# A change to a kernel

A Trainium2 kernel in raw Bass for eight cores. Each change is traced through the code before it is run; then its result is given, and at the end why.

## The inputs

From the reference program:

~~~python
D_MODEL = 1024
BATCH = 8
SEQ = 2048
DEPTH = 2
CHUNK = 64
Q_BLOCK = 128
N_BRANCH = 3
BRANCH_WIDTH = D_MODEL // 2
ATT_HEADS = 4
ATT_QK_DIM = BRANCH_WIDTH // (2 * ATT_HEADS)
ATT_V_DIM = 2 * ATT_QK_DIM
ATT_QK_WIDTH = ATT_HEADS * 2 * ATT_QK_DIM
POOL_GROUPS = 4
POOL_WINDOWS = (2, 4, 8, 16)
POOL_GROUP_DIM = BRANCH_WIDTH // POOL_GROUPS
SGU_GROUPS = 4
SGU_BLOCK = 128
SGU_GROUP_DIM = BRANCH_WIDTH // SGU_GROUPS
IN_SPLIT_SIZES = (ATT_QK_WIDTH, ATT_QK_WIDTH, BRANCH_WIDTH, BRANCH_WIDTH,
                  BRANCH_WIDTH, BRANCH_WIDTH,
                  BRANCH_WIDTH, BRANCH_WIDTH, BRANCH_WIDTH)
IN_WIDTH = sum(IN_SPLIT_SIZES)
NORM_EPS = 1e-6
def setup_inputs(seed: int = 0) -> dict:
    key = jax.random.key(seed)
    ks = jax.random.split(key, 24)
    n = jax.random.normal
    L, D, W = DEPTH, D_MODEL, BRANCH_WIDTH
    return {
        "x": n(ks[0], (BATCH, SEQ, D), jnp.float32),
        "pre_norm_g": 1.0 + 0.05 * n(ks[1], (L, D), jnp.float32),
        "post_norm_g": 1.0 + 0.05 * n(ks[2], (L, D), jnp.float32),
        "w_in": n(ks[3], (L, D, IN_WIDTH), jnp.float32) * D ** -0.5,
        "lambda_q1": 0.1 * n(ks[4], (L, ATT_QK_DIM), jnp.float32),
        "lambda_k1": 0.1 * n(ks[5], (L, ATT_QK_DIM), jnp.float32),
        "lambda_q2": 0.1 * n(ks[6], (L, ATT_QK_DIM), jnp.float32),
        "lambda_k2": 0.1 * n(ks[7], (L, ATT_QK_DIM), jnp.float32),
        "attn_subln_g": 1.0 + 0.05 * n(ks[8], (L, ATT_V_DIM), jnp.float32),
        "pool_w": n(ks[9], (L, POOL_GROUPS, POOL_GROUP_DIM, POOL_GROUP_DIM), jnp.float32) * POOL_GROUP_DIM ** -0.5,
        "pool_b": 0.02 * n(ks[10], (L, POOL_GROUPS, POOL_GROUP_DIM), jnp.float32),
        "pool_scale": 1.0 + 0.1 * n(ks[11], (L, W), jnp.float32),
        "sgu_ln_g": 1.0 + 0.05 * n(ks[12], (L, W), jnp.float32),
        "sgu_ln_b": 0.02 * n(ks[13], (L, W), jnp.float32),
        "sgu_w": n(ks[14], (L, SGU_GROUPS, SGU_BLOCK, SGU_BLOCK), jnp.float32) * SGU_BLOCK ** -0.5,
        "sgu_b": 1.0 + 0.05 * n(ks[15], (L, SGU_GROUPS, SGU_BLOCK), jnp.float32),
        "w_branch": n(ks[16], (L, N_BRANCH, W, D), jnp.float32) * W ** -0.5,
        "w_merge": n(ks[17], (L, D, N_BRANCH * D), jnp.float32) * D ** -0.5,
        "b_merge": 0.02 * n(ks[18], (L, N_BRANCH * D), jnp.float32),
        "w_out": n(ks[19], (L, D, D), jnp.float32) * D ** -0.5,
    }
~~~

## The kernel

This version passes the check below.

~~~python
import math
import numpy as np
import concourse.bass as bass
import concourse.mybir as mybir
from concourse.bass_utils import run_bass_kernel_spmd
F32 = mybir.dt.float32
BF16 = mybir.dt.bfloat16
AF = mybir.ActivationFunctionType
ALU = mybir.AluOpType
L = 2
T = 2048
D = 1024
NT = 16
EPS = 1e-6
NS = 3
SLOT = 4608
NPP = 33
NP = 16 + 1040
WIN_OFF = {"V": (0, 512), "GA": (512, 512), "QK0": (1024, 256), "QK1": (1280, 256), "QK2": (1536, 256),
           "QK3": (1792, 256), "GB": (2048, 512), "PIN": (2560, 512), "GC": (3072, 512), "SU": (3584, 512),
           "SV": (4096, 512)}
BLOCKS = []
for _l in range(L):
    for _k in ("V", "GA", "QK0", "QK1", "QK2", "QK3", "PIN", "GB", "SV", "GC", "SU"):
        BLOCKS.append((_l, _k))
    for _hf in range(2):
        for _c in range(8):
            BLOCKS.append((_l, f"C{_hf}_{_c}"))
        BLOCKS.append((_l, f"WO{_hf}_0"))
        BLOCKS.append((_l, f"WO{_hf}_1"))
BLOCK_NO = {b: i for i, b in enumerate(BLOCKS)}
ITEMS = [(h, qb, kt, kt - 4 * qb) for h in range(4) for qb in range(4) for kt in range(4 * qb + 4)]
NI = len(ITEMS) // 4
POOL_UNITS = [(g, hp) for g in (3, 2, 1, 0) for hp in range(2)]
FIRST_QK = [(0, 0), (0, 4), (0, 1), (0, 5)]
LATER_QK = [(h, u) for h in range(4) for u in (0, 4, 1, 5, 2, 6, 3, 7) if (h, u) not in FIRST_QK]
BLOCK_END = [g for g, (h, qb, kt, r) in enumerate(ITEMS) if r == 3]
BACKGROUND = [[] for _ in ITEMS]
for _n, _hu in enumerate(LATER_QK):
    BACKGROUND[5 * _n].append(("QK",) + _hu)
for _n, _g in enumerate(BLOCK_END[:-1]):
    BACKGROUND[_g + 8].append(("TE", _n // 4, _n % 4))
def o_place(j, m):
    a = 2 * j + m
    return 4 + a // 3, (a % 3) * 130
class Banks:
    def __init__(self):
        self.n = [0] * 8
        self.at = {}
    def take(self, key, b):
        self.n[b] += 1
        self.at[key] = (b, self.n[b])
        return self.n[b]
class Mem:
    pass
def build():
    nc = bass.Bass("TRN2", target_bir_lowering=False)
    M = Mem()
    def din(name, shape):
        return nc.dram_tensor(name, shape, F32, kind="ExternalInput").ap()
    M.x_d = din("x", [T, D])
    M.w_in_d = din("w_in_p", [L, 128, 8, 4608])
    M.w_c_d = din("w_c", [L, 8, 128, SLOT])
    M.w_out_d = din("w_out_p", [L, 128, 8, 1024])
    M.pool_w_d = din("pool_w_p", [L, 128, 4, 128])
    M.sgu_w_d = din("sgu_wT", [L, 128, 4, 128])
    M.vec_pp_d = din("vec_pp", [128, L * NPP])
    M.pre_g_d = din("pre_g_rep", [128, L, 1024])
    M.post_g_d = din("post_g_rep", [128, L, 1024])
    M.ln_g_d = din("ln_g_rep", [128, L, 512])
    M.ln_b_d = din("ln_b_rep", [128, L, 512])
    M.sgu_b_d = din("sgu_b_rep", [128, L, 512])
    M.lam_d = din("lam_rep", [128, L, 4, 64])
    M.ident_d = din("ident", [128, 128])
    M.rcnt_d = din("rcnt", [128, 4, 16])
    M.mask_a_d = din("mask_a", [128, 128])
    M.mask_b_d = din("mask_b", [128, 64])
    M.y_d = nc.dram_tensor("y", [T, D], F32, kind="ExternalOutput").ap()
    sb = nc.alloc_sbuf_tensor
    M.X = sb("X", [128, NT, D], F32)
    M.HT = sb("HT", [128, 8, T], BF16)
    M.YA = sb("YA", [128, 4, T], BF16)
    M.RING = sb("RING", [128, NS, SLOT], BF16)
    M.GREP = sb("GREP", [128, D], F32)
    M.IDENT = sb("IDENT", [128, 128], BF16)
    M.VPP = sb("VPP", [128, L * NPP], F32)
    M.PW = sb("PW", [128, 4, 128], BF16)
    M.SW = sb("SW", [128, 4, 128], BF16)
    M.RCNT = sb("RCNT", [128, 4, 16], F32)
    M.ST = sb("ST", [128, 64], F32)
    M.ST2 = sb("ST2", [128, 64], F32)
    M.JL = sb("JL", [128, 2, 64], F32)
    M.MA = sb("MA", [128, 128], BF16)
    M.MB = sb("MB", [128, 64], BF16)
    M.NHALF = sb("NHALF", [128, 16], F32)
    M.OR = sb("OR", [128, 2, 4], F32)
    M.OSS = sb("OSS", [128, 4], F32)
    M.RS = sb("RS", [128, 4, 2], F32)
    M.PS = nc.alloc_psum_tensor("PS", [128, 8, 512], F32)
    tmp = nc.sbuf_tensor
    with tmp("LAMV", [128, 4, 64], F32) as M.LAMV, tmp("VA", [128, NT, 4, 130], BF16) as M.VA, \
            tmp("OS", [128, 4, 2, 130], F32) as M.OS, tmp("OUN", [128, 4, 128], F32) as M.OUN, \
            tmp("T1", [128, 4, 128], F32) as M.T1:
        with tmp("PTB", [128, 3, 2, 512], BF16) as M.PTB, tmp("QK", [128, 2, 2, T], BF16) as M.QK:
            pass
        with tmp("XS", [128, 2, D], BF16) as M.XS, tmp("JA", [128, D], BF16) as M.JA:
            pass
    with tmp("YB", [128, 4, T], BF16) as M.YB, tmp("YC", [128, 4, T], BF16) as M.YC:
        with tmp("PIN", [128, 2, NP], F32) as M.PIN, tmp("WA", [128, NP], F32) as M.WA, \
                tmp("WB", [128, NP], F32) as M.WB, tmp("PL", [128, 2, 1024], BF16) as M.PL, \
                tmp("T16", [128, 16], F32) as M.T16, tmp("TMPB", [128, 2, 512], BF16) as M.TMPB, \
                tmp("ONB", [128, 2, 4, 128], BF16) as M.ONB:
            pass
        with tmp("LNG", [128, 3, 512], F32) as M.LNG, tmp("GV", [128, NT, 512], BF16) as M.GV, \
                tmp("TMPC", [128, 2, 512], BF16) as M.TMPC, tmp("VN", [128, 512], F32) as M.VN, \
                tmp("VNB", [128, 2, 512], BF16) as M.VNB, tmp("BST", [128, NT, 6], F32) as M.BST, \
                tmp("MV", [128, NT, 2], F32) as M.MV:
            pass
        with tmp("MG", [128, 8, 1024], BF16) as M.MG, tmp("GT", [128, 3, 512], BF16) as M.GT, \
                tmp("M0", [128, 512], F32) as M.M0, tmp("M1", [128, 512], F32) as M.M1, \
                tmp("OT", [128, 2, 512], F32) as M.OT, tmp("JC", [128, 512], BF16) as M.JC:
            pass
    sem = nc.alloc_semaphore
    S = Mem()
    S.vpp, S.rcnt, S.ident, S.mask = sem("vpp_in"), sem("rcnt_in"), sem("ident_in"), sem("mask_in")
    S.x = [sem(f"x_in{g}") for g in range(4)]
    S.ring = [sem(f"ring_in{s}") for s in range(NS)]
    S.grep, S.pw, S.sw, S.lamv = sem("grep_in"), sem("pw_in"), sem("sw_in"), sem("lamv_in")
    S.lng = [sem(f"lng_in{j}") for j in range(3)]
    S.out = sem("y_out")
    S.full = [sem(f"bank_full{b}") for b in range(8)]
    S.drained = [sem(f"bank_drained{b}") for b in range(8)]
    S.lam_exp, S.ss, S.sq = sem("lam_exp"), sem("x_squares"), sem("x_roots")
    S.ssq, S.vn, S.pss, S.psq = sem("sgu_roots"), sem("sgu_scaled"), sem("out_squares"), sem("out_roots")
    S.const, S.lam, S.zero, S.rstd, S.xs = sem("consts_done"), sem("lam_done"), sem("zeros_done"), sem("rstd_done"), sem("xs_done")
    S.dve, S.oss, S.onb, S.pl = sem("dve_step"), sem("o_squares"), sem("onb_done"), sem("pooled")
    S.mv, S.lnc, S.vnb, S.yc = sem("sgu_stats"), sem("sgu_coefs"), sem("vnb_done"), sem("yc_mixed")
    S.pssum, S.xd, S.swz = sem("out_sums"), sem("x_upper_done"), sem("sw_masked")
    S.nhalf, S.oms, S.orstd = sem("minus_half_set"), sem("o_mean_squares"), sem("o_rstd")
    S.yb, S.ycp, S.m0, S.mg, S.xp = sem("yb_done"), sem("yc_gated"), sem("m0_done"), sem("mg_done"), sem("x_lower_done")
    B = Banks()
    last_use = {}
    pe_program(nc, M, S, B, last_use)
    act_program(nc, M, S, B)
    dve_program(nc, M, S, B)
    pool_program(nc, M, S, B, last_use)
    sp_program(nc, M, S, B)
    return nc
def ring_slot(l, kind):
    i = BLOCK_NO[(l, kind)]
    return i % NS, 16 * (i // NS + 1)
def pe_program(nc, M, S, B, last_use):
    pe = nc.tensor
    PS, HT, RING = M.PS, M.HT, M.RING
    seen = {}
    def filled(ins, key):
        b, n = B.at[key]
        ins.then_inc(S.full[b], 1)
    def open_bank(key, b):
        n = B.take(key, b)
        if n > 1:
            pe.wait_ge(S.drained[b], n - 1)
    def wait_drained(key):
        b, n = B.at[key]
        if seen.get(b, 0) < n:
            pe.wait_ge(S.drained[b], n)
            seen[b] = n
    def weights(l, kind):
        s, n = ring_slot(l, kind)
        pe.wait_ge(S.ring[s], n)
        return RING[:, s, :]
    def proj_fm(W, col0, tb, key, b):
        open_bank(key, b)
        for k in range(8):
            ins = pe.matmul(out=PS[:, b, :], lhsT=W[:, k, col0:col0 + 128], rhs=HT[:, k, tb * 512:(tb + 1) * 512],
                            start=(k == 0), stop=(k == 7))
        filled(ins, key)
    def proj_tm(W, t, key, b):
        open_bank(key, b)
        for k in range(8):
            ins = pe.matmul(out=PS[:, b, :], lhsT=HT[:, k, t * 128:(t + 1) * 128], rhs=W[:, k, :],
                            start=(k == 0), stop=(k == 7))
        filled(ins, key)
    def k8(W, n):
        return W[:, 0:8 * n].rearrange("p (k n) -> p k n", k=8)
    pe.wait_ge(S.ident, 16)
    pe.wait_ge(S.mask, 32)
    for l in range(L):
        Wv = None
        def v_tile(t):
            wait_drained(("TR", l, 4 * (t // 4) + 3))
            proj_tm(Wv, t, ("V", l, t), 2 + t % 4)
        for g in range(4):
            for t in range(4 * g, 4 * g + 4):
                pb = 6 + t % 2
                PT = PS[:, pb, :].bitcast(BF16).rearrange("p (k n) -> p k n", k=8)
                pe.wait_ge(S.xs, 16 * l + t + 1)
                open_bank(("TR", l, t), pb)
                for k in range(8):
                    ins = pe.transpose(out=PT[:, k, :], in_=M.XS[:, t % 2, k * 128:(k + 1) * 128], identity=M.IDENT[:])
                filled(ins, ("TR", l, t))
            if g == 1:
                Wv = k8(weights(l, "V"), 512)
            if g >= 1:
                for t in range(4 * g - 4, 4 * g):
                    v_tile(t)
        for t in range(12, 16):
            v_tile(t)
        last_use[(l, "V")] = ("V", l, 15)
        W = k8(weights(l, "GA"), 512)
        for c in range(4):
            for tb in range(4):
                proj_fm(W, c * 128, tb, ("GA", l, c, tb), 4 + tb)
        last_use[(l, "GA")] = ("GA", l, 3, 3)
        holder = {}
        def qk_matmul(h, u, k, b):
            if h not in holder:
                holder[h] = k8(weights(l, f"QK{h}"), 256)
            key = ("QK", l, h, u)
            if k == 0:
                open_bank(key, b)
            col0, tb = (u // 4) * 128, u % 4
            ins = pe.matmul(out=PS[:, b, :], lhsT=holder[h][:, k, col0:col0 + 128],
                            rhs=HT[:, k, tb * 512:(tb + 1) * 512], start=(k == 0), stop=(k == 7))
            if k == 7:
                filled(ins, key)
            if u == 7 and k == 7:
                last_use[(l, f"QK{h}")] = key
        def qk_unit(h, u, b):
            for k in range(8):
                qk_matmul(h, u, k, b)
        def te_unit(h, qb):
            n = 4 * h + qb
            key = ("TE", l, h, qb)
            pe.wait_ge(S.onb, 16 * l + n + 1)
            open_bank(key, 7)
            for j in range(4):
                ins = pe.transpose(out=PS[:, 7, :].bitcast(BF16)[:, j * 128:(j + 1) * 128], in_=M.ONB[:, n % 2, j, :],
                                   identity=M.IDENT[:])
            filled(ins, key)
        def scores(g):
            h, qb, kt, r = ITEMS[g]
            c0 = 128 * max(r, 0)
            b0 = 2 * (g % 2)
            wait_drained(("QK", l, h, 4 + kt // 4))
            wait_drained(("QK", l, h, qb))
            if g < 2:
                pe.wait_ge(S.drained[b0], B.n[b0])
            open_bank(("S", l, g), b0 + 1)
            for m in range(2):
                rows = slice(64 * m, 64 * m + 64)
                ins = pe.matmul(out=PS[:, b0 + m, c0:512], lhsT=M.QK[rows, h % 2, 1, kt * 128:(kt + 1) * 128],
                                rhs=M.QK[rows, h % 2, 0, qb * 512 + c0:(qb + 1) * 512],
                                start=True, stop=(r < 0), skip_group_check=True)
            if r >= 0:
                for m in range(2):
                    rows = slice(64 * m, 64 * m + 64)
                    ins = pe.matmul(out=PS[:, b0 + m, c0:c0 + 64], lhsT=M.MA[rows, :], rhs=M.MB[rows, :],
                                    start=False, stop=True, skip_group_check=True)
            filled(ins, ("S", l, g))
        def weighted(g):
            h, qb, kt, r = ITEMS[g]
            wait_drained(("S", l, g))
            for j in range(max(r, 0), 4):
                for m in range(2):
                    b, c = o_place(j, m)
                    first = kt == 0 and c == 0
                    if first:
                        open_bank(("O", l, h, qb, b), b)
                    ins = pe.matmul(out=PS[:, b, c:c + 130], lhsT=M.PTB[:, g % 3, m, j * 128:(j + 1) * 128],
                                    rhs=M.VA[:, kt, h, 0:130], start=first, stop=(r == j), skip_group_check=True)
                    if (r, j, m) in ((1, 1, 0), (2, 2, 1), (3, 3, 1)):
                        filled(ins, ("O", l, h, qb, b))
        for n, (h, u) in enumerate(FIRST_QK):
            qk_unit(h, u, 4 + n)
        for t in range(12, 16):
            wait_drained(("V", l, t))
        pe.wait_ge(S.zero, l + 1)
        scores(0)
        scores(1)
        for g in range(len(ITEMS)):
            if g + 2 < len(ITEMS):
                scores(g + 2)
            weighted(g)
            for kind, h, n in BACKGROUND[g]:
                if kind == "QK":
                    qk_unit(h, n, 7)
                else:
                    te_unit(h, n)
        Wp = k8(weights(l, "PIN"), 512)
        Wg = k8(weights(l, "GB"), 512)
        pe.wait_ge(S.pw, 16 * (l + 1))
        def pool_mm(ui, rr):
            g, hp = POOL_UNITS[ui]
            pe.wait_ge(S.pl, 8 * l + ui + 1)
            for j in range(2):
                b = (rr + j) % 8
                key = ("PM", l, ui, j)
                open_bank(key, b)
                ins = pe.matmul(out=PS[:, b, :], lhsT=M.PW[:, g, :], rhs=M.PL[:, hp, j * 512:(j + 1) * 512],
                                start=True, stop=True)
                filled(ins, key)
        rr = 0
        for ui, (g, hp) in enumerate(POOL_UNITS):
            for j in range(2):
                proj_fm(Wp, g * 128, 2 * hp + j, ("PIN", l, ui, j), rr % 8)
                rr += 1
            for j in range(2):
                proj_fm(Wg, g * 128, 2 * hp + j, ("GB", l, ui, j), rr % 8)
                rr += 1
            if ui == 0:
                te_unit(3, 3)
            if ui > 0:
                pool_mm(ui - 1, rr)
                rr += 2
        pool_mm(7, rr)
        last_use[(l, "PIN")] = ("PIN", l, 7, 1)
        last_use[(l, "GB")] = ("GB", l, 7, 1)
        W = k8(weights(l, "SV"), 512)
        for t in range(NT):
            proj_tm(W, t, ("SV", l, t), t % 8)
        last_use[(l, "SV")] = ("SV", l, 15)
        Wc = k8(weights(l, "GC"), 512)
        Wu = k8(weights(l, "SU"), 512)
        def gc_su(u):
            tb, c = (u % 16) // 4, u % 4
            if u < 16:
                proj_fm(Wc, c * 128, tb, ("GC", l, u), 4 + u % 4)
            else:
                proj_fm(Wu, c * 128, tb, ("SU", l, u - 16), 4 + u % 4)
        for u in range(8):
            gc_su(u)
        pe.wait_ge(S.sw, 16 * (l + 1))
        pe.wait_ge(S.swz, l + 1)
        u = 8
        for t in range(NT):
            pe.wait_ge(S.vnb, 16 * l + t + 1)
            open_bank(("MX", l, t), t % 4)
            for g in range(4):
                ins = pe.matmul(out=PS[:, t % 4, g * 128:(g + 1) * 128], lhsT=M.VNB[:, t % 2, g * 128:(g + 1) * 128],
                                rhs=M.SW[:, g, :], start=True, stop=True, skip_group_check=True)
            filled(ins, ("MX", l, t))
            for _ in range(2):
                if u < 32:
                    gc_su(u)
                    u += 1
        last_use[(l, "GC")] = ("GC", l, 15)
        last_use[(l, "SU")] = ("SU", l, 15)
        pe.wait_ge(S.yb, 16 * (l + 1))
        pe.wait_ge(S.ycp, 16 * (l + 1))
        pe.wait_ge(S.yc, 16 * (l + 1))
        wait_drained(("TE", l, 3, 3))
        Ys = (M.YA, M.YB, M.YC)
        rr = 0
        for hf in range(2):
            for c in range(8):
                W = weights(l, f"C{hf}_{c}")
                for tbl in range(2):
                    tb = 2 * hf + tbl
                    for n in range(3):
                        b = rr % 8
                        rr += 1
                        key = ("G", l, hf, c, tbl, n)
                        open_bank(key, b)
                        for k in range(8):
                            ins = pe.matmul(out=PS[:, b, :], lhsT=W[:, (n * 8 + k) * 128:(n * 8 + k + 1) * 128],
                                            rhs=HT[:, k, tb * 512:(tb + 1) * 512], start=(k == 0), stop=(k == 7))
                        filled(ins, key)
                    for n in range(3):
                        b = rr % 8
                        rr += 1
                        key = ("BR", l, hf, c, tbl, n)
                        open_bank(key, b)
                        for k in range(4):
                            o = 3072 + (n * 4 + k) * 128
                            ins = pe.matmul(out=PS[:, b, :], lhsT=W[:, o:o + 128],
                                            rhs=Ys[n][:, k, tb * 512:(tb + 1) * 512], start=(k == 0), stop=(k == 3))
                        filled(ins, key)
                last_use[(l, f"C{hf}_{c}")] = ("BR", l, hf, c, 1, 2)
            Wo = [k8(weights(l, f"WO{hf}_{hc}"), 512) for hc in range(2)]
            for tl in range(8):
                t = hf * 8 + tl
                pe.wait_ge(S.mg, 32 * l + 16 * hf + 15 + tl // 4)
                for hc in range(2):
                    b = rr % 8
                    rr += 1
                    key = ("WO", l, t, hc)
                    open_bank(key, b)
                    for k in range(8):
                        ins = pe.matmul(out=PS[:, b, :], lhsT=M.MG[:, k, tl * 128:(tl + 1) * 128], rhs=Wo[hc][:, k, :],
                                        start=(k == 0), stop=(k == 7))
                    filled(ins, key)
            last_use[(l, f"WO{hf}_0")] = ("WO", l, hf * 8 + 7, 0)
            last_use[(l, f"WO{hf}_1")] = ("WO", l, hf * 8 + 7, 1)
def act_program(nc, M, S, B):
    act = nc.scalar
    PS = M.PS
    def wait_full(key):
        b, n = B.at[key]
        act.wait_ge(S.full[b], n)
        return b
    def drain(ins, b):
        ins.then_inc(S.drained[b], 1)
    def pp(l, j):
        return M.VPP[:, l * NPP + j:l * NPP + j + 1]
    act.dma_start(out=M.GREP[:], in_=M.pre_g_d[:, 0, :]).then_inc(S.grep, 16)
    act.dma_start(out=M.LAMV[:], in_=M.lam_d[:, 0]).then_inc(S.lamv, 16)
    act.wait_ge(S.vpp, 16)
    for l in range(L):
        act.wait_ge(S.lam, 4 * l + 2)
        act.activation(out=M.ST[:, 2:4], in_=M.ST[:, 0:2], func=AF.Exp).then_inc(S.lam_exp, 1)
        def stats(g):
            for t in range(4 * g, 4 * g + 4):
                if l == 0:
                    act.wait_ge(S.x[t // 4], 64)
                else:
                    act.wait_ge(S.xp, 16 * (l - 1) + t + 1)
                    act.wait_ge(S.xd, 16 * (l - 1) + t + 1)
                if t > 4 * g:
                    act.wait_ge(S.ss, 16 * l + t)
                act.activation(out=M.JA[:], in_=M.X[:, t, :], func=AF.Square,
                               accum_out=M.ST2[:, 16 + t:17 + t]).then_inc(S.ss, 1)
            act.wait_ge(S.ss, 16 * l + 4 * g + 4)
            act.activation(out=M.ST2[:, 32 + 4 * g:36 + 4 * g], in_=M.ST2[:, 16 + 4 * g:20 + 4 * g],
                           func=AF.Sqrt, scale=1.0 / D, bias=EPS).then_inc(S.sq, 1)
        stats(0)
        for g in range(4):
            if g + 1 < 4:
                stats(g + 1)
            for t in range(4 * g, 4 * g + 4):
                b = wait_full(("TR", l, t))
                PT = PS[:, b, :].bitcast(BF16).rearrange("p (k n) -> p k n", k=8)
                drain(act.copy(out=M.HT[:, :, t * 128:(t + 1) * 128], in_=PT), b)
        for c in range(4):
            for tb in range(4):
                b = wait_full(("GA", l, c, tb))
                drain(act.activation(out=M.YA[:, c, tb * 512:(tb + 1) * 512], in_=PS[:, b, :], func=AF.Silu), b)
        for g, (h, qb, kt, r) in enumerate(ITEMS):
            c0 = 128 * max(r, 0)
            b = wait_full(("S", l, g))
            drain(act.activation(out=M.PTB[:, g % 3, :, c0:512], in_=PS[:, b - 1:b + 1, c0:512], func=AF.Exp,
                                 scale=0.125), b)
        act.wait_ge(S.const, 2 * l + 2)
        def pm_out(ui):
            g, hp = POOL_UNITS[ui]
            for j in range(2):
                p = 2 * ui + j
                b = wait_full(("PM", l, ui, j))
                if p >= 2:
                    act.wait_ge(S.yb, 16 * l + p - 1)
                drain(act.activation(out=M.TMPB[:, j, :], in_=PS[:, b, :], func=AF.Identity, scale=pp(l, 28 + g),
                                     bias=M.ST[:, 10 + g:11 + g]), b)
        for ui, (g, hp) in enumerate(POOL_UNITS):
            for j in range(2):
                c0 = 16 + 16 * hp + j * 512
                b = wait_full(("PIN", l, ui, j))
                if ui >= 2:
                    act.wait_ge(S.pl, 8 * l + ui - 1)
                ins = act.copy(out=M.PIN[:, hp, c0:c0 + 512], in_=PS[:, b, :])
                if hp == 0 and j == 1:
                    if ui >= 1:
                        act.wait_ge(S.pl, 8 * l + ui)
                    ins = act.copy(out=M.PIN[:, 1, 16:32], in_=PS[:, b, 496:512])
                drain(ins, b)
            for j in range(2):
                tb = 2 * hp + j
                b = wait_full(("GB", l, ui, j))
                drain(act.activation(out=M.YB[:, g, tb * 512:(tb + 1) * 512], in_=PS[:, b, :], func=AF.Silu), b)
            if ui > 0:
                pm_out(ui - 1)
        pm_out(7)
        act.wait_ge(S.yb, 16 * (l + 1))
        for t in range(NT):
            b = wait_full(("SV", l, t))
            drain(act.activation(out=M.GV[:, t, :], in_=PS[:, b, :], func=AF.Gelu), b)
        def gc_su(u):
            if u < 16:
                tb, c = u // 4, u % 4
                b = wait_full(("GC", l, u))
                drain(act.activation(out=M.YC[:, c, tb * 512:(tb + 1) * 512], in_=PS[:, b, :], func=AF.Silu), b)
            else:
                s = u - 16
                b = wait_full(("SU", l, s))
                if s >= 2:
                    act.wait_ge(S.ycp, 16 * l + s - 1)
                drain(act.activation(out=M.TMPC[:, s % 2, :], in_=PS[:, b, :], func=AF.Gelu), b)
        def norm(t):
            if t > 0:
                act.wait_ge(S.vnb, 16 * l + t)
            act.activation(out=M.VN[:], in_=M.GV[:, t, :], func=AF.Identity, scale=M.ST2[:, t:t + 1],
                           bias=M.ST2[:, 16 + t:17 + t]).then_inc(S.vn, 1)
        for u in range(8):
            gc_su(u)
        act.wait_ge(S.mv, 16 * (l + 1))
        act.activation(out=M.ST2[:, 32:48], in_=M.MV[:, :, 1], func=AF.Sqrt, scale=1.0, bias=EPS).then_inc(S.ssq, 1)
        act.wait_ge(S.lnc, 2 * (l + 1))
        norm(0)
        u = 8
        for t in range(NT):
            if t + 1 < NT:
                norm(t + 1)
            for _ in range(2):
                if u < 32:
                    gc_su(u)
                    u += 1
        before = None
        for hf in range(2):
            for c in range(8):
                for tbl in range(2):
                    for n in range(3):
                        b = wait_full(("G", l, hf, c, tbl, n))
                        if before is not None:
                            pb, pn = B.at[("BR", l) + before + (n,)]
                            act.wait_ge(S.drained[pb], pn)
                        drain(act.activation(out=M.GT[:, n, :], in_=PS[:, b, :], func=AF.Sigmoid, bias=pp(l, n * 8 + c)), b)
                    before = (hf, c, tbl)
            for tl in range(8):
                t = hf * 8 + tl
                for hc in range(2):
                    b = wait_full(("WO", l, t, hc))
                    if hc == 1:
                        act.wait_ge(S.pss, 32 * l + 2 * t + 1)
                    act.activation(out=M.JC[:], in_=PS[:, b, :], func=AF.Square,
                                   accum_out=M.ST[:, 16 + 2 * t + hc:17 + 2 * t + hc]).then_inc(S.pss, 1)
                act.wait_ge(S.pssum, 16 * l + t + 1)
                act.activation(out=M.ST2[:, 16 + t:17 + t], in_=M.ST2[:, t:t + 1], func=AF.Sqrt, scale=1.0 / D,
                               bias=EPS).then_inc(S.psq, 1)
def dve_program(nc, M, S, B):
    dve = nc.vector
    PS, ST, ST2 = M.PS, M.ST, M.ST2
    steps = [0]
    def wait_full(key):
        b, n = B.at[key]
        dve.wait_ge(S.full[b], n)
        return b
    def wait_drained(key):
        b, n = B.at[key]
        dve.wait_ge(S.drained[b], n)
    def drain(ins, b):
        ins.then_inc(S.drained[b], 1)
    def step(ins):
        ins.then_inc(S.dve, 1)
        steps[0] += 1
    def stepped():
        dve.wait_ge(S.dve, steps[0])
    def pp(l, j, n=1):
        return M.VPP[:, l * NPP + j:l * NPP + j + n]
    dve.wait_ge(S.vpp, 16)
    for l in range(L):
        lam_init = 0.8 - 0.6 * math.exp(-0.3 * l)
        if l > 0:
            dve.wait_ge(S.xp, 16 * l)
            dve.wait_ge(S.xd, 16 * l)
        dve.tensor_scalar(out=ST[:, 9:10], in0=pp(l, 32), scalar1=(1.0 - lam_init), scalar2=None,
                          op0=ALU.mult).then_inc(S.const, 1)
        dve.tensor_tensor(out=ST[:, 10:14], in0=pp(l, 24, 4), in1=pp(l, 28, 4), op=ALU.mult).then_inc(S.const, 1)
        dve.wait_ge(S.lamv, 16 * (l + 1))
        for j in range(2):
            dve.scalar_tensor_tensor(out=M.JL[:, j, :], in0=M.LAMV[:, 2 * j, :], scalar=1.0, in1=M.LAMV[:, 2 * j + 1, :],
                                     op0=ALU.mult, op1=ALU.mult, accum_out=ST[:, j:j + 1]).then_inc(S.lam, 1)
        dve.wait_ge(S.lam_exp, l + 1)
        dve.tensor_tensor(out=ST[:, 4:5], in0=ST[:, 3:4], in1=ST[:, 2:3], op=ALU.subtract).then_inc(S.lam, 1)
        dve.wait_ge(S.lam, 4 * l + 3)
        dve.tensor_scalar(out=ST[:, 8:9], in0=ST[:, 4:5], scalar1=-lam_init, scalar2=None, op0=ALU.add).then_inc(S.lam, 1)
        dve.memset(M.VA[:, :, :, 128:130], 1.0).then_inc(S.zero, 1)
        def recip(g):
            dve.wait_ge(S.sq, 4 * l + g + 1)
            dve.reciprocal(out=ST2[:, 48 + 4 * g:52 + 4 * g], in_=ST2[:, 32 + 4 * g:36 + 4 * g]).then_inc(S.rstd, 1)
        def v_out(t):
            b = wait_full(("V", l, t))
            drain(dve.tensor_copy(out=M.VA[:, t, :, 0:128], in_=PS[:, b, :].rearrange("p (h d) -> p h d", h=4)), b)
        recip(0)
        dve.wait_ge(S.grep, 16 * (2 * l + 1))
        for g in range(4):
            dve.wait_ge(S.rstd, 4 * l + g + 1)
            for t in range(4 * g, 4 * g + 4):
                if t >= 2:
                    wait_full(("TR", l, t - 2))
                dve.scalar_tensor_tensor(out=M.XS[:, t % 2, :], in0=M.X[:, t, :], scalar=ST2[:, 48 + t:49 + t],
                                         in1=M.GREP[:], op0=ALU.mult, op1=ALU.mult).then_inc(S.xs, 1)
            if g + 1 < 4:
                recip(g + 1)
            if g >= 1:
                for t in range(4 * g - 4, 4 * g):
                    v_out(t)
        for t in range(12, 16):
            v_out(t)
        def qk_out(h, u):
            b = wait_full(("QK", l, h, u))
            cs = slice((u % 4) * 512, (u % 4 + 1) * 512)
            drain(dve.tensor_copy(out=M.QK[:, h % 2, u // 4, cs], in_=PS[:, b, :]), b)
        def te_out(h, qb):
            b = wait_full(("TE", l, h, qb))
            ya = M.YA[:, h, qb * 512:(qb + 1) * 512]
            drain(dve.scalar_tensor_tensor(out=ya, in0=PS[:, b, :].bitcast(BF16)[:, 0:512], scalar=ST[:, 9:10], in1=ya,
                                           op0=ALU.mult, op1=ALU.mult), b)
        def o_out(h, qb, b, n):
            wait_full(("O", l, h, qb, b))
            a = 3 * (b - 4)
            drain(dve.tensor_copy(out=M.OS.rearrange("p j m c -> p (j m c)")[:, a * 130:(a + n) * 130],
                                  in_=PS[:, b, 0:n * 130]), b)
        def combine(h, qb):
            for b in range(4, 7):
                wait_drained(("O", l, h, qb, b))
            step(dve.reciprocal(out=M.RS[:], in_=M.OS[:, :, :, 128]))
            stepped()
            step(dve.tensor_scalar(out=M.RS[:, :, 1], in0=M.RS[:, :, 1], scalar1=ST[:, 8:9], scalar2=None, op0=ALU.mult))
            step(dve.tensor_tensor(out=M.OUN[:], in0=M.OS[:, :, 0, 0:128],
                                   in1=M.RS[:, :, 0].unsqueeze(2).to_broadcast([128, 4, 128]), op=ALU.mult))
            stepped()
            step(dve.tensor_tensor(out=M.T1[:], in0=M.OS[:, :, 1, 0:128],
                                   in1=M.RS[:, :, 1].unsqueeze(2).to_broadcast([128, 4, 128]), op=ALU.mult))
            stepped()
            step(dve.tensor_tensor(out=M.OUN[:], in0=M.OUN[:], in1=M.T1[:], op=ALU.add))
            stepped()
            step(dve.tensor_tensor(out=M.T1[:], in0=M.OUN[:], in1=M.OUN[:], op=ALU.mult))
            stepped()
            dve.tensor_reduce(out=M.OSS[:], in_=M.T1[:], op=ALU.add, axis=mybir.AxisListType.X).then_inc(S.oss, 1)
        def onb(h, qb):
            n = 4 * h + qb
            dve.wait_ge(S.orstd, 16 * l + n + 1)
            if n >= 2:
                wait_full(("TE", l, (n - 2) // 4, (n - 2) % 4))
            dve.tensor_tensor(out=M.ONB[:, n % 2, :, :], in0=M.OUN[:],
                              in1=M.OR[:, 1, :].unsqueeze(2).to_broadcast([128, 4, 128]), op=ALU.mult).then_inc(S.onb, 1)
        for h, u in FIRST_QK:
            qk_out(h, u)
        for tb in range(4):
            wait_drained(("GA", l, 3, tb))
        dve.wait_ge(S.lam, 4 * l + 4)
        due = None
        for g, (h, qb, kt, r) in enumerate(ITEMS):
            if r in (1, 2, 3):
                o_out(h, qb, r + 3, 2 if r == 3 else 3)
            if r == 3:
                combine(h, qb)
                due = (g + 3, h, qb)
            if due and g == due[0]:
                onb(*due[1:])
                due = None
            for kind, hh, n in BACKGROUND[g]:
                if kind == "QK":
                    qk_out(hh, n)
                else:
                    te_out(hh, n)
        onb(3, 3)
        dve.memset(M.PIN[:, :, 0:16], 0.0)
        dve.memset(M.WA[:, 0:16], 0.0)
        step(dve.memset(M.WB[:, 0:16], 0.0))
        dve.wait_ge(S.rcnt, 16)
        for ui, (g, hp) in enumerate(POOL_UNITS):
            h0 = 16 * hp
            n = 1024 + h0
            w = 2 ** (g + 1)
            P = M.PIN[:, hp, :]
            wait_drained(("PIN", l, ui, 0))
            wait_drained(("PIN", l, ui, 1))
            src = P
            sh, bi = 1, 0
            while sh < w:
                dst = (M.WA, M.WB)[bi % 2]
                stepped()
                step(dve.tensor_tensor(out=dst[:, 16:16 + n], in0=src[:, 16:16 + n], in1=src[:, 16 - sh:16 - sh + n],
                                       op=ALU.add))
                src = dst
                sh *= 2
                bi += 1
            d0 = 16 + h0
            stepped()
            if ui >= 2:
                wait_full(("PM", l, ui - 2, 1))
            ins = dve.scalar_tensor_tensor(out=M.PL[:, hp, :], in0=src[:, d0:d0 + 1024], scalar=1.0 / w,
                                           in1=P[:, d0:d0 + 1024], op0=ALU.mult, op1=ALU.subtract)
            if hp == 0:
                step(ins)
                step(dve.tensor_tensor(out=M.T16[:], in0=src[:, 16:32], in1=M.RCNT[:, g, :], op=ALU.mult))
                stepped()
                ins = dve.tensor_tensor(out=M.PL[:, 0, 0:16], in0=M.T16[:], in1=P[:, 16:32], op=ALU.subtract)
            ins.then_inc(S.pl, 1)
            if ui == 0:
                te_out(3, 3)
        dve.wait_ge(S.sw, 16 * (l + 1))
        dve.memset(M.SW[64:128, :, 0:64], 0.0).then_inc(S.swz, 1)
        for t in range(NT):
            wait_drained(("SV", l, t))
            step(dve.bn_stats(out=M.BST[:, t, :], in_=M.GV[:, t, :]))
            stepped()
            dve.bn_aggr(out=M.MV[:, t, :], in_=M.BST[:, t, :]).then_inc(S.mv, 1)
        dve.wait_ge(S.ssq, l + 1)
        dve.reciprocal(out=ST2[:, 0:16], in_=ST2[:, 32:48]).then_inc(S.lnc, 1)
        dve.wait_ge(S.lnc, 2 * l + 1)
        dve.scalar_tensor_tensor(out=ST2[:, 16:32], in0=M.MV[:, :, 0], scalar=-1.0, in1=ST2[:, 0:16],
                                 op0=ALU.mult, op1=ALU.mult).then_inc(S.lnc, 1)
        for j in range(3):
            dve.wait_ge(S.lng[j], 16 * (l + 1))
        def norm(t):
            dve.wait_ge(S.vn, 16 * l + t + 1)
            step(dve.tensor_tensor(out=M.VN[:], in0=M.VN[:], in1=M.LNG[:, 0, :], op=ALU.mult))
            if t >= 2:
                wait_full(("MX", l, t - 2))
            stepped()
            dve.tensor_tensor(out=M.VNB[:, t % 2, :], in0=M.VN[:], in1=M.LNG[:, 1, :], op=ALU.add).then_inc(S.vnb, 1)
        norm(0)
        for t in range(NT):
            tb = t // 4
            if t + 1 < NT:
                norm(t + 1)
            b = wait_full(("MX", l, t))
            key = ("MX", l, t)
            drain(dve.tensor_tensor(out=M.GV[:, t, :], in0=PS[:, b, :], in1=M.LNG[:, 2, :], op=ALU.add), b)
            wait_drained(key)
            wait_drained(("GC", l, 4 * tb + 3))
            gated = [s for s in range(4 * tb, 4 * tb + 4) if 4 + s // 2 < t]
            if gated:
                dve.wait_ge(S.ycp, 16 * l + gated[-1] + 1)
            yc = M.YC[:, :, t * 128:(t + 1) * 128]
            dve.tensor_tensor(out=yc, in0=yc, in1=M.GV[:, t, :].rearrange("p (g i) -> p g i", g=4),
                              op=ALU.mult).then_inc(S.yc, 1)
        it = 0
        for hf in range(2):
            for c in range(8):
                for tbl in range(2):
                    done = 32 * l + it
                    for n in range(3):
                        wait_drained(("G", l, hf, c, tbl, n))
                        b = wait_full(("BR", l, hf, c, tbl, n))
                        if n < 2:
                            if done > 0:
                                dve.wait_ge(S.mg, done)
                        else:
                            dve.wait_ge(S.m0, done + 1)
                        drain(dve.tensor_tensor(out=(M.M0, M.M1, M.M1)[n][:], in0=PS[:, b, :], in1=M.GT[:, n, :],
                                                op=ALU.mult), b)
                    it += 1
            dve.wait_ge(S.grep, 16 * (2 * l + 2))
            for tl in range(8):
                t = hf * 8 + tl
                dve.wait_ge(S.pss, 32 * l + 2 * t + 2)
                dve.tensor_tensor(out=ST2[:, t:t + 1], in0=ST[:, 16 + 2 * t:17 + 2 * t], in1=ST[:, 17 + 2 * t:18 + 2 * t],
                                  op=ALU.add).then_inc(S.pssum, 1)
                dve.wait_ge(S.psq, 16 * l + t + 1)
                step(dve.reciprocal(out=ST2[:, 32 + t:33 + t], in_=ST2[:, 16 + t:17 + t]))
                stepped()
                for hc in range(2):
                    b = wait_full(("WO", l, t, hc))
                    if hc == 0 and 16 * l + t > 0:
                        dve.wait_ge(S.xp, 16 * l + t)
                    if hc == 1 and 16 * l + t > 0:
                        dve.wait_ge(S.xd, 16 * l + t)
                    drain(dve.scalar_tensor_tensor(out=M.OT[:, hc, :], in0=PS[:, b, :], scalar=ST2[:, 32 + t:33 + t],
                                                   in1=M.GREP[:, hc * 512:(hc + 1) * 512], op0=ALU.mult, op1=ALU.mult), b)
                wait_drained(("WO", l, t, 1))
                dve.tensor_tensor(out=M.X[:, t, 512:1024], in0=M.X[:, t, 512:1024], in1=M.OT[:, 1, :],
                                  op=ALU.add).then_inc(S.xd, 1)
def pool_program(nc, M, S, B, last_use):
    pool = nc.gpsimd
    nxt = [0]
    def wait_drained(key):
        b, n = B.at[key]
        pool.wait_ge(S.drained[b], n)
    def load():
        i = nxt[0]
        if i >= len(BLOCKS):
            return
        nxt[0] += 1
        l, kind = BLOCKS[i]
        slot = M.RING[:, i % NS, :]
        if i >= NS:
            b, n = B.at[last_use[BLOCKS[i - NS]]]
            pool.wait_ge(S.full[b], n)
        if kind in WIN_OFF:
            c0, n = WIN_OFF[kind]
            out = slot[:, 0:8 * n].rearrange("p (k n) -> p k n", k=8)
            src = M.w_in_d[l, :, :, c0:c0 + n]
        elif kind.startswith("C"):
            out = slot
            src = M.w_c_d[l, int(kind.split("_")[1])]
        else:
            hc = int(kind.split("_")[1])
            out = slot[:, 0:4096].rearrange("p (k n) -> p k n", k=8)
            src = M.w_out_d[l, :, :, hc * 512:(hc + 1) * 512]
        pool.dma_start(out=out, in_=src).then_inc(S.ring[i % NS], 16)
    pool.dma_start(out=M.IDENT[:], in_=M.ident_d).then_inc(S.ident, 16)
    pool.dma_start(out=M.MA[:], in_=M.mask_a_d).then_inc(S.mask, 16)
    pool.dma_start(out=M.MB[:], in_=M.mask_b_d).then_inc(S.mask, 16)
    pool.wait_ge(S.x[0], 64)
    load()
    for g in range(1, 4):
        pool.wait_ge(S.x[g], 64)
    load()
    load()
    for l in range(L):
        if l > 0:
            b, n = B.at[("PM", l - 1, 7, 1)]
            pool.wait_ge(S.full[b], n)
            b, n = B.at[("MX", l - 1, NT - 1)]
            pool.wait_ge(S.full[b], n)
        pool.dma_start(out=M.PW[:], in_=M.pool_w_d[l]).then_inc(S.pw, 16)
        pool.dma_start(out=M.SW[:], in_=M.sgu_w_d[l]).then_inc(S.sw, 16)
        for _ in range(2):
            load()
        if l == 0:
            pool.memset(M.NHALF[:], -0.5).then_inc(S.nhalf, 1)
            pool.wait_ge(S.nhalf, 1)
        for n in range(16):
            if n in (2, 6, 10, 14):
                load()
            pool.wait_ge(S.oss, 16 * l + n + 1)
            pool.tensor_scalar(out=M.OR[:, 0, :], in0=M.OSS[:], scalar1=1.0 / 128, scalar2=EPS, op0=ALU.mult,
                               op1=ALU.add).then_inc(S.oms, 1)
            pool.wait_ge(S.oms, 16 * l + n + 1)
            pool.tensor_tensor(out=M.OR[:, 1, :], in0=M.OR[:, 0, :], in1=M.NHALF[:, 0:4], op=ALU.pow).then_inc(S.orstd, 1)
        for ui in range(9):
            if ui == 7:
                load()
                load()
            if ui > 0:
                g, hp = POOL_UNITS[ui - 1]
                for j in range(2):
                    cs = slice((2 * hp + j) * 512, (2 * hp + j + 1) * 512)
                    wait_drained(("PM", l, ui - 1, j))
                    pool.tensor_tensor(out=M.YB[:, g, cs], in0=M.YB[:, g, cs], in1=M.TMPB[:, j, :],
                                       op=ALU.mult).then_inc(S.yb, 1)
        load()
        load()
        for s in range(16):
            tb, c = s // 4, s % 4
            cs = slice(tb * 512, (tb + 1) * 512)
            wait_drained(("SU", l, s))
            t_hi = min(4 * tb + 3, 4 + s // 2)
            if t_hi >= 4 * tb:
                pool.wait_ge(S.yc, 16 * l + t_hi + 1)
            pool.tensor_tensor(out=M.YC[:, c, cs], in0=M.YC[:, c, cs], in1=M.TMPC[:, s % 2, :],
                               op=ALU.mult).then_inc(S.ycp, 1)
        load()
        it = 0
        for hf in range(2):
            for c in range(8):
                for tbl in range(2):
                    wait_drained(("BR", l, hf, c, tbl, 0))
                    wait_drained(("BR", l, hf, c, tbl, 1))
                    pool.tensor_tensor(out=M.M0[:], in0=M.M0[:], in1=M.M1[:], op=ALU.add).then_inc(S.m0, 1)
                    it += 1
                    wait_drained(("BR", l, hf, c, tbl, 2))
                    pool.wait_ge(S.m0, 32 * l + it)
                    if hf == 1 and c == 0 and tbl == 0:
                        b, n = B.at[("WO", l, 7, 1)]
                        pool.wait_ge(S.full[b], n)
                    pool.tensor_tensor(out=M.MG[:, c, tbl * 512:(tbl + 1) * 512], in0=M.M0[:], in1=M.M1[:],
                                       op=ALU.add).then_inc(S.mg, 1)
                load()
            for tl in range(8):
                t = hf * 8 + tl
                wait_drained(("WO", l, t, 0))
                pool.tensor_tensor(out=M.X[:, t, 0:512], in0=M.X[:, t, 0:512], in1=M.OT[:, 0, :],
                                   op=ALU.add).then_inc(S.xp, 1)
            load()
            load()
def sp_program(nc, M, S, B):
    sp = nc.sync
    sp.dma_start(out=M.VPP[:], in_=M.vec_pp_d).then_inc(S.vpp, 16)
    sp.dma_start(out=M.RCNT[:], in_=M.rcnt_d).then_inc(S.rcnt, 16)
    for t in range(NT):
        sp.dma_start(out=M.X[:, t, :], in_=M.x_d[t * 128:(t + 1) * 128, :]).then_inc(S.x[t // 4], 16)
    for l in range(L):
        if l > 0:
            sp.wait_ge(S.xp, 16 * l)
            sp.wait_ge(S.xd, 16 * l)
            sp.dma_start(out=M.GREP[:], in_=M.pre_g_d[:, l, :]).then_inc(S.grep, 16)
            sp.dma_start(out=M.LAMV[:], in_=M.lam_d[:, l]).then_inc(S.lamv, 16)
        sp.wait_ge(S.xs, 16 * (l + 1))
        sp.dma_start(out=M.GREP[:], in_=M.post_g_d[:, l, :]).then_inc(S.grep, 16)
        sp.wait_ge(S.yb, 16 * (l + 1))
        for j, src in enumerate((M.ln_g_d, M.ln_b_d, M.sgu_b_d)):
            sp.dma_start(out=M.LNG[:, j, :], in_=src[:, l, :]).then_inc(S.lng[j], 16)
    for t in range(NT):
        sp.wait_ge(S.xp, 16 * (L - 1) + t + 1)
        sp.wait_ge(S.xd, 16 * (L - 1) + t + 1)
        sp.dma_start(out=M.y_d[t * 128:(t + 1) * 128, :], in_=M.X[:, t, :]).then_inc(S.out, 16)
    sp.wait_ge(S.out, 16 * NT)
def _prep_weights(inp):
    f = np.float32
    w_in = np.asarray(inp["w_in"], f)
    cols = list(range(1024, 1536)) + list(range(1536, 2048))
    for h in range(4):
        cols += list(range(h * 128, (h + 1) * 128)) + list(range(512 + h * 128, 512 + (h + 1) * 128))
    cols += list(range(2560, 3072)) + list(range(2048, 2560)) + list(range(4096, 4608)) + \
        list(range(3072, 3584)) + list(range(3584, 4096))
    cols = np.array(cols)
    w_in_p = np.ascontiguousarray(w_in[:, :, cols].reshape(L, 8, 128, 4608).transpose(0, 2, 1, 3))
    w_merge = np.asarray(inp["w_merge"], f)
    w_branch = np.asarray(inp["w_branch"], f)
    wm = w_merge.reshape(L, 8, 128, 3, 8, 128)
    wm = wm.transpose(0, 4, 2, 3, 1, 5).reshape(L, 8, 128, 3072)
    wb = w_branch.reshape(L, 3, 4, 128, 8, 128)
    wb = wb.transpose(0, 4, 3, 1, 2, 5).reshape(L, 8, 128, 1536)
    w_c = np.ascontiguousarray(np.concatenate([wm, wb], axis=-1))
    w_out = np.asarray(inp["w_out"], f)
    w_out_p = np.ascontiguousarray(w_out.reshape(L, 8, 128, 1024).transpose(0, 2, 1, 3))
    pool_w_p = np.ascontiguousarray(np.asarray(inp["pool_w"], f).transpose(0, 2, 1, 3))
    sgu_wT = np.ascontiguousarray(np.asarray(inp["sgu_w"], f).transpose(0, 3, 1, 2))
    vec = np.zeros((128, L * NPP), f)
    for l in range(L):
        vec[:, l * NPP:l * NPP + 24] = np.asarray(inp["b_merge"], f)[l].reshape(24, 128).T
        vec[:, l * NPP + 24:l * NPP + 28] = np.asarray(inp["pool_b"], f)[l].T
        vec[:, l * NPP + 28:l * NPP + 32] = np.asarray(inp["pool_scale"], f)[l].reshape(4, 128).T
        vec[:, l * NPP + 32] = np.asarray(inp["attn_subln_g"], f)[l]
    def rep(a):
        a = np.asarray(a, f)
        return np.ascontiguousarray(np.broadcast_to(a[None], (128,) + a.shape))
    lam = np.stack([np.asarray(inp[k], f) for k in ("lambda_q1", "lambda_k1", "lambda_q2", "lambda_k2")], axis=1)
    mask_a, mask_b = np.zeros((128, 128), f), np.zeros((128, 64), f)
    mask_a[0::64, 64:] = 1.0
    mask_b[0::64, :] = -30000.0
    rc = np.zeros((4, 16), f)
    for g in range(4):
        w = 2 ** (g + 1)
        for t in range(16):
            rc[g, t] = 1.0 / min(t + 1, w)
    return {
        "w_in_p": w_in_p, "w_c": w_c, "w_out_p": w_out_p, "pool_w_p": pool_w_p, "sgu_wT": sgu_wT,
        "vec_pp": vec, "pre_g_rep": rep(inp["pre_norm_g"]), "post_g_rep": rep(inp["post_norm_g"]),
        "ln_g_rep": rep(inp["sgu_ln_g"]), "ln_b_rep": rep(inp["sgu_ln_b"]),
        "sgu_b_rep": rep(np.asarray(inp["sgu_b"], f).reshape(L, 512)), "lam_rep": rep(lam),
        "ident": np.eye(128, dtype=f), "rcnt": rep(rc),
        "mask_a": mask_a, "mask_b": mask_b,
    }
def kernel(**inputs):
    x = np.asarray(inputs["x"], np.float32)
    B = x.shape[0]
    shared = _prep_weights(inputs)
    nc = build()
    in_maps = []
    for b in range(B):
        m = dict(shared)
        m["x"] = np.ascontiguousarray(x[b])
        in_maps.append(m)
    res = run_bass_kernel_spmd(nc, in_maps, core_ids=list(range(B)))
    return np.stack([np.asarray(r["y"], np.float32) for r in res.results], axis=0)
~~~

## The check

Each version is built for the chip and then run in the instruction-level simulator with its race detector on. The run must end, and the outputs must be finite and agree with the reference within bounds. A version can fail by a data race, a semaphore race, a deadlock, NaN or inf, wrong values, a read of memory that it has not written, or a refusal by the build. The simulator fills memory that was never written with NaN and refuses most reads of bytes that still belong to an earlier tile.

## Change 1, to the kernel above

~~~diff
--- before.py
+++ after.py
@@ -30,7 +30,6 @@
         BLOCKS.append((_l, f"WO{_hf}_1"))
 BLOCK_NO = {b: i for i, b in enumerate(BLOCKS)}
 ITEMS = [(h, qb, kt, kt - 4 * qb) for h in range(4) for qb in range(4) for kt in range(4 * qb + 4)]
-NI = len(ITEMS) // 4
 POOL_UNITS = [(g, hp) for g in (3, 2, 1, 0) for hp in range(2)]
 FIRST_QK = [(0, 0), (0, 4), (0, 1), (0, 5)]
 LATER_QK = [(h, u) for h in range(4) for u in (0, 4, 1, 5, 2, 6, 3, 7) if (h, u) not in FIRST_QK]
@@ -101,7 +100,7 @@
     with tmp("LAMV", [128, 4, 64], F32) as M.LAMV, tmp("VA", [128, NT, 4, 130], BF16) as M.VA, \
             tmp("OS", [128, 4, 2, 130], F32) as M.OS, tmp("OUN", [128, 4, 128], F32) as M.OUN, \
             tmp("T1", [128, 4, 128], F32) as M.T1:
-        with tmp("PTB", [128, 3, 2, 512], BF16) as M.PTB, tmp("QK", [128, 2, 2, T], BF16) as M.QK:
+        with tmp("PTB", [128, 3, 2, 512], BF16) as M.PTB, tmp("QK", [128, 2, 3, T], BF16) as M.QK:
             pass
         with tmp("XS", [128, 2, D], BF16) as M.XS, tmp("JA", [128, D], BF16) as M.JA:
             pass
@@ -248,14 +247,11 @@
                 pe.wait_ge(S.drained[b0], B.n[b0])
             open_bank(("S", l, g), b0 + 1)
             for m in range(2):
-                rows = slice(64 * m, 64 * m + 64)
-                ins = pe.matmul(out=PS[:, b0 + m, c0:512], lhsT=M.QK[rows, h % 2, 1, kt * 128:(kt + 1) * 128],
-                                rhs=M.QK[rows, h % 2, 0, qb * 512 + c0:(qb + 1) * 512],
+                ins = pe.matmul(out=PS[:, b0 + m, c0:512], lhsT=M.QK[:, h % 2, 2, kt * 128:(kt + 1) * 128],
+                                rhs=M.QK[:, h % 2, m, qb * 512 + c0:(qb + 1) * 512],
                                 start=True, stop=(r < 0), skip_group_check=True)
-            if r >= 0:
-                for m in range(2):
-                    rows = slice(64 * m, 64 * m + 64)
-                    ins = pe.matmul(out=PS[:, b0 + m, c0:c0 + 64], lhsT=M.MA[rows, :], rhs=M.MB[rows, :],
+                if r >= 0:
+                    ins = pe.matmul(out=PS[:, b0 + m, c0:c0 + 64], lhsT=M.MA[:], rhs=M.MB[:],
                                     start=False, stop=True, skip_group_check=True)
             filled(ins, ("S", l, g))
         def weighted(g):
@@ -275,7 +271,7 @@
             qk_unit(h, u, 4 + n)
         for t in range(12, 16):
             wait_drained(("V", l, t))
-        pe.wait_ge(S.zero, l + 1)
+        pe.wait_ge(S.zero, 3 * (l + 1))
         scores(0)
         scores(1)
         for g in range(len(ITEMS)):
@@ -562,6 +558,8 @@
         dve.tensor_tensor(out=ST[:, 4:5], in0=ST[:, 3:4], in1=ST[:, 2:3], op=ALU.subtract).then_inc(S.lam, 1)
         dve.wait_ge(S.lam, 4 * l + 3)
         dve.tensor_scalar(out=ST[:, 8:9], in0=ST[:, 4:5], scalar1=-lam_init, scalar2=None, op0=ALU.add).then_inc(S.lam, 1)
+        dve.memset(M.QK[64:128, :, 0, :], 0.0).then_inc(S.zero, 1)
+        dve.memset(M.QK[0:64, :, 1, :], 0.0).then_inc(S.zero, 1)
         dve.memset(M.VA[:, :, :, 128:130], 1.0).then_inc(S.zero, 1)
         def recip(g):
             dve.wait_ge(S.sq, 4 * l + g + 1)
@@ -588,7 +586,11 @@
         def qk_out(h, u):
             b = wait_full(("QK", l, h, u))
             cs = slice((u % 4) * 512, (u % 4 + 1) * 512)
-            drain(dve.tensor_copy(out=M.QK[:, h % 2, u // 4, cs], in_=PS[:, b, :]), b)
+            if u >= 4:
+                drain(dve.tensor_copy(out=M.QK[:, h % 2, 2, cs], in_=PS[:, b, :]), b)
+            else:
+                dve.tensor_copy(out=M.QK[0:64, h % 2, 0, cs], in_=PS[0:64, b, :])
+                drain(dve.tensor_copy(out=M.QK[64:128, h % 2, 1, cs], in_=PS[64:128, b, :]), b)
         def te_out(h, qb):
             b = wait_full(("TE", l, h, qb))
             ya = M.YA[:, h, qb * 512:(qb + 1) * 512]
@@ -910,8 +912,8 @@
         return np.ascontiguousarray(np.broadcast_to(a[None], (128,) + a.shape))
     lam = np.stack([np.asarray(inp[k], f) for k in ("lambda_q1", "lambda_k1", "lambda_q2", "lambda_k2")], axis=1)
     mask_a, mask_b = np.zeros((128, 128), f), np.zeros((128, 64), f)
-    mask_a[0::64, 64:] = 1.0
-    mask_b[0::64, :] = -30000.0
+    mask_a[0, 64:] = 1.0
+    mask_b[0, :] = -30000.0
     rc = np.zeros((4, 16), f)
     for g in range(4):
         w = 2 ** (g + 1)
~~~

### Trace

1. The diff, hunk by hunk.
 - `NI` is removed.
 - `QK` grows from `[128, 2, 2, T]` to `[128, 2, 3, T]`.
 - `scores` reads K from index 2 on all 128 rows, Q from index `m`, and uses the full `MA`/`MB` inside the `m` loop. The banks stay `b0` and `b0+1`.
 - The PE wait on `S.zero` becomes `3 * (l + 1)`.
 - Two DVE memsets zero half of index 0 and half of index 1, each with an increment of `S.zero`.
 - `qk_out` sends K to index 2 and splits Q into two half-partition copies.
 - The host masks keep one nonzero row, row 0.

2. `NI`: no printed line other than its definition uses it. Closed.

3. Space. The permanent tensors sum as follows: X 65536, HT 32768, YA 16384, RING 27648, GREP 4096, and the small ones (IDENT through RS) 4376, total 150808 bytes per partition. The attention region is LAMV 1024, VA 16640, OS 4160, OUN 2048, T1 2048, which is 25920, then PTB 6144 and QK, now 2·3·2048·2 = 24576. It ends at 56640, up from 48448. The SGU region was already larger: YB and YC 32768, LNG 6144, GV 16384, TMPC, VN and VNB 2048 each, BST 384, MV 128, ending at 61952. The peak is therefore unchanged at 212760, under about 208 KiB. The Trainium skill's SBUF page gives about 208 KiB usable. The build has room.

4. Aliasing inside the attention block. `XS` (4096) and `JA` (2048) start where PTB starts, at 25920, and end at 32064. QK starts at 32064. Can the early memsets on QK hit live `XS` or `JA`? No, since the two ranges only touch at 32064.

5. Aliasing with the second block, which starts at the same base. YB covers 0..16384 and YC 16384..32768. PIN ends at 41216, WA at 45440, WB at 49664, PL at 53760, T16 at 53824, TMPB at 55872, and ONB runs from 55872 to 57920. Which of these is live during attention? `onb` writes `M.ONB[:, n % 2, :, :]` inside the ITEMS loop, and `te_unit` reads it there. The old QK ended at 48448, below ONB. The new QK ends at 56640, so 55872..56640 is shared: 768 bytes. All sizes are multiples of 64, and rounding to 128 would shift both sides equally (OS on one side, T16 on the other).

6. Which elements share. QK `[1, 2, :]` starts at 32064 + 12288 + 8192 = 52544 and ends at 56640. Its last 768 bytes are columns 1664..2047, the K tiles kt = 13, 14, 15 of odd heads. In ONB they are buffer 0, j = 0, 1, 2, so every even `n`.

7. Timing for head 1. A head has 4+8+12+16 = 40 items, so h = 1 holds g = 40..79, with block ends 43, 51, 63, 79. `LATER_QK` holds four units of head 0, then eight of head 1. Unit (1, 7) is number 11 and sits in `BACKGROUND[55]`. At g = 55 DVE writes K columns 1536..2047 to `M.QK[:, 1, 2, cs]`. The block (1, 2) has n = 6, ends at g = 63, and its `due` is g = 66, where DVE writes ONB buffer 0. That overwrites K columns 1664..2047. The scores of qb = 3 with kt = 13, 14, 15 are g = 77, 78, 79, issued by PE in loop trips 75, 76, 77. Nothing rewrites the K columns between g = 66 and those trips. Head 3 repeats this: (3, 7) is unit 27 at g = 135, and n = 14 is written at g = 146.

8. Is this overlap unordered, hence a race? `te_unit(1, 2)` is at 63 + 8 = 71 and waits `S.onb` for at least 7 (l = 0), so PE has seen the ONB write before it issues scores(77) in trip 75. On the other side, QK (2, 0) on bank 7 at g = 60 waits for the drain of (1, 7). The O banks of block (1, 2), filled from g = 61, are waited for by DVE before its `onb` for n = 6. So K write, ONB write and K read are strictly ordered. Next, TE(1, 0) reads ONB buffer 0 at PE trip 51, before QK(1, 7) at trip 55, whose full count DVE waits for. The n = 8 ONB write (g = 86) follows the O fulls of g = 79, hence the last reads. No race arises; the stale read is deterministic.

9. What the read meets. For g = 77 the stationary operand is QK columns 1664..1791, exactly ONB buffer 0, j = 0. These bytes were last written under the name ONB, so they hold another tensor's data. The check refuses such a read. Were it let through, the values would be finite normalised attention outputs in place of K, and heads 1 and 3 would be wrong for queries from 1536 on.

10. Other overlaps. TMPB, PL, T16, WA and WB now lie partly under QK too. DVE's memsets of PIN, WA and WB come after `combine(3, 3)`, which waits for the last O banks, so every score is complete. ACT's `TMPB` writes come after its last Exp. Closed.

11. Memsets and `S.zero`. Three increments per layer, all from DVE, give 3 and 6, which matches the wait. For l = 1 DVE first waits `S.xp` and `S.xd` at 16, so the YC, GV and MG contents under QK are dead. Rows 64:128 of index 0 and 0:64 of index 1 are never written by `qk_out`, so the zeros survive both heads' slots.

12. `qk_out` for Q: the first copy has no increment; the second carries the drain. Could the drain come before the first copy ends? The second copy starts in partition quadrant 2, the first in quadrant 0. By the Trainium skill's VectorE page (a model of held instructions), an instruction whose start quadrant differs from the previous one starts only when every earlier Vector instruction has finished. Closed. Both copies have one PSUM input and an SBUF output, which is legal.

13. Scores arithmetic: Q index `m` is zero outside its 64 rows, so a 128-row contraction gives the half product. The mask now has one row of 1 times -30000 over 128 rows, one addition as before. `start=True` for m = 1 targets another bank than the mask matmul of m = 0, so no accumulation bits are lost.

14. Forecast: the arithmetic, counts and space hold. The one certain fault is the enlarged QK reaching 768 bytes into ONB, met first in layer 0 at item g = 77, when PE reads K bytes that ONB owns. The ordering of step 8 removes a race as the first symptom. A refused read of another tile's data ranks first, with wrong values behind it.

Verdict before the run: it reads memory that it has not written, or goes out of bounds (chance of passing: 4 in 100).

### Result

The version read memory that it had not written, or went out of bounds.

~~~text
RuntimeError: Attempt to read data for sbuf tensor QK (id: 31) accessed memory that's potentially conflicting with
  - ONB (line 111, 
~~~

## Trying a fix

Steps 5, 6 and 9 found this fault: the message's QK (id: 31) is the tensor read, and ONB, cited at line 111, is the one sharing its last 768 bytes. ONB must lie outside QK; allocating it directly after QK keeps both live through attention.

~~~diff
--- before.py
+++ after.py
@@ -101,5 +101,6 @@
             tmp("OS", [128, 4, 2, 130], F32) as M.OS, tmp("OUN", [128, 4, 128], F32) as M.OUN, \
             tmp("T1", [128, 4, 128], F32) as M.T1:
-        with tmp("PTB", [128, 3, 2, 512], BF16) as M.PTB, tmp("QK", [128, 2, 3, T], BF16) as M.QK:
+        with tmp("PTB", [128, 3, 2, 512], BF16) as M.PTB, tmp("QK", [128, 2, 3, T], BF16) as M.QK, \
+                tmp("ONB", [128, 2, 4, 128], BF16) as M.ONB:
             pass
         with tmp("XS", [128, 2, D], BF16) as M.XS, tmp("JA", [128, D], BF16) as M.JA:
@@ -108,6 +109,5 @@
         with tmp("PIN", [128, 2, NP], F32) as M.PIN, tmp("WA", [128, NP], F32) as M.WA, \
                 tmp("WB", [128, NP], F32) as M.WB, tmp("PL", [128, 2, 1024], BF16) as M.PL, \
-                tmp("T16", [128, 16], F32) as M.T16, tmp("TMPB", [128, 2, 512], BF16) as M.TMPB, \
-                tmp("ONB", [128, 2, 4, 128], BF16) as M.ONB:
+                tmp("T16", [128, 16], F32) as M.T16, tmp("TMPB", [128, 2, 512], BF16) as M.TMPB:
             pass
         with tmp("LNG", [128, 3, 512], F32) as M.LNG, tmp("GV", [128, NT, 512], BF16) as M.GV, \
~~~

ONB moves to 56640..58688, past QK and past TMPB, which ends the pooling block at 55872, so the late te_unit(3, 3) still reads intact bytes. The SGU region still ends at 61952, leaving the peak at 212760. ONB now overlaps only TMPC, VN and OT; PE order and the S.xp and S.xd waits separate those uses. The unsignalled first Q copy remains the main risk of a hidden second fault. Chance of passing: 90 in 100.

The patched version passed the check.

The run confirms that the change passes once `ONB` lies after `QK`; the patched version was not run on a chip. The patch cures the fault, adds no wait and gives up no part of the change: only the attention group grows, to 58688. `ONB` could likely also follow `T1`, before `PTB`. The pass does not prove the unsignalled first Q copy beyond the simulator.

## Why change 1 failed

The rule that decides the case comes from the check's text: most reads under the first name of bytes that a later write under another name has taken are refused. The overlap and the order of the writes come from the code. Before the change the old `QK` ended at 48448, below `ONB`, and that alone kept them apart. A chip would be harmed too (not run): PE would use attention outputs as K, in heads 1 and 3.

The trace in hindsight. Steps 5 to 7 decided it: the byte map, the shared bytes, and the order g = 55, 66, 77 all recount.

Step 8: "QK (2, 0) on bank 7 at g = 60 waits for the drain of (1, 7)" skips a holder: TE (1, 1) takes bank 7 at g = 59, and (2, 0) waits for that drain, which implies the earlier one.

Step 9: "wrong for queries from 1536 on" is false; kt = 13 has c0 = 128, so the first affected query is 1664.

Step 10: "now lie partly under QK" is false. All five lie wholly under it, and `WA` already lay wholly under the old one.

The patched version settles the doubts of steps 11, 12 and 13 for the simulator only.

To carry over. When a temporary in one of several groups stacked on the same base grows, recompute its end against every tensor of the other groups that is live at the same time, even if the peak total does not change.
